# A change to a kernel

A Trainium2 kernel in raw Bass. Each change is traced through the code before it is run; then its result is given, and at the end why.

## The inputs

From the reference program:

~~~python
D_MODEL = 1024
BATCH = 1
SEQ = 256
DEPTH = 2
HEAD_DIM = 64
D_MIX = D_MODEL
RWKV_HEADS = (3 * D_MIX) // (8 * HEAD_DIM)
D_RWKV = RWKV_HEADS * HEAD_DIM
ATTN_HEADS = (3 * D_MIX) // (8 * HEAD_DIM)
D_ATTN = ATTN_HEADS * HEAD_DIM
D_CONV = D_MIX - D_RWKV - D_ATTN
DECAY_LORA = 32
ICLR_LORA = 32
GATE_LORA = 64
CONV_WIDTH = 31
DILATED_PATTERNS = ((128, 1), (512, 4), (2048, 16))
ATTN_BLOCK = 128
D_FF = 2816
NORM_EPS = 1e-6
RWKV_GN_EPS = 64e-5
CONV_LN_EPS = 1e-5
D_SHIFT = 3 * D_RWKV + DECAY_LORA + ICLR_LORA + GATE_LORA
D_IN = D_SHIFT + 3 * D_ATTN + 2 * D_CONV
DEPTH_2 = 1
D_MIX_2 = D_MODEL
ATTN_WIDTH = D_MIX_2 // 2
CONV_WIDTH_2 = D_MIX_2 // 4
POOL_WIDTH = D_MIX_2 - ATTN_WIDTH - CONV_WIDTH_2
N_ATTN_HEADS = ATTN_WIDTH // HEAD_DIM
POOL_WINDOWS = (2, 4, 8, 16)
N_POOL_GROUPS = len(POOL_WINDOWS)
POOL_GROUP = POOL_WIDTH // N_POOL_GROUPS
CONV_K = 3
MOBA_BLOCK = 256
MOBA_TOP_K = 3
NUM_BUCKETS = 32
MAX_DISTANCE = 1024
LN_EPS = 1e-5
NEG_INF = -1e30
def setup_inputs(seed=0):
    out = dict(first_inputs(seed))
    for name, value in second_inputs(seed + 1).items():
        if name != "x":
            out[name + "_2"] = value
    return out
def setup_inputs(seed=0):
    import zlib
    import numpy as np
    out = dict(_drawn_inputs(seed))
    spreads = {}
    factors = {'rwkv_w2': 4.036,
     'rwkv_k_k': 3.358,
     'rwkv_ln_b': 7.518,
     'attn_q_norm': 5.203,
     'attn_k_norm': 5.025,
     'conv_dw_b': 3.351,
     'conv_ln_b': 7.426,
     'ln1_g_2': 2.835}
    for name, (base, spread) in spreads.items():
        noise = np.random.default_rng([zlib.crc32(name.encode()), seed]).standard_normal(out[name].shape)
        drawn = base * np.exp(spread * noise) if base else spread * noise
        out[name] = __import__('jax').numpy.asarray(drawn.astype(out[name].dtype))
    for name, factor in factors.items():
        out[name] = (out[name] * factor).astype(out[name].dtype)
    return out
~~~

## The kernel

This version passes the check below. Parts that the changes do not touch are left out, as marked.

~~~python
from contextlib import ExitStack
import numpy as np
import concourse.bass as bass
from concourse import mybir
F32 = mybir.dt.float32
F32R = mybir.dt.float32r
ALU = mybir.AluOpType
ACT = mybir.ActivationFunctionType
AX = mybir.AxisListType.X
P = 128
SEQ, D, DEPTH = 256, 1024, 2
NT = SEQ // P
KC = D // P
# ... lines 14 to 19 left out
NH1, NH2 = 6, 8
# ... lines 21 to 31 left out
TILE2_SLOTS = ["up1", "down1", "gate0", "up0", "down0", "gate1", "up1", "down1", "gate0", "up0"]
OUT2_SLOTS = ["down0", "gate1", "up1", "down1"]
OUT2_PAIRS = (0, 2, 1, 3)
KINDS = ["gate", "up", "down"]
assert GROUPS == 11 and NCH == 23 and DEPTH == 2
R, K, V, LORA, AQ, AK, AV, CU, CG = 0, 3, 6, 9, 10, 13, 16, 19, 21
# ... lines 38 to 42 left out
    rows, at = {}, 0
# ... lines 44 to 50 left out
ROWS, NROWS = param_rows()
B_TAP2, B_BIAS, B_CONV, B_POOL, B_ROWS = 0, 44, 88, 94, 96
def constants():
# ... lines 54 to 61 left out
    parts = {
# ... lines 63 to 84 left out
    at, cols = 0, {}
# ... lines 86 to 94 left out
    hot = np.zeros((33, 384), np.float32)
    hot[bucket, np.arange(384)] = (d >= 0)
    hot[32] = np.where(d < 0, NEG, 0.0)
    heads = f(np.arange(12 * 64)[None, :] // 64 == np.arange(12)[:, None])
    return packed, cols, hot, heads
def chain_plan():
# ... lines 101 to 111 left out
    last = {}
# ... lines 113 to 143 left out
def build(nc, a, out):
    packed_cols = constants()[1]
    ctx = ExitStack()
    with ctx:
        def sb(name, shape):
            return ctx.enter_context(nc.sbuf_tensor(name, shape, F32))
# ... lines 150 to 152 left out
        used = {n: ctx.enter_context(nc.semaphore(f"used_{n}")) for n in KINDS}
# ... lines 154 to 161 left out
        tab_ones = ctx.enter_context(nc.semaphore("tab_ones"))
        tab_psum = ctx.enter_context(nc.semaphore("tab_psum"))
        tab_turned = ctx.enter_context(nc.semaphore("tab_turned"))
        biasrow_mm = ctx.enter_context(nc.semaphore("biasrow_mm"))
# ... lines 166 to 184 left out
        S = {n: ctx.enter_context(nc.semaphore(n)) for n in names}
        past = dict.fromkeys(names, 0)
# ... lines 187 to 195 left out
        row_now = sb("row_now", [P, P])
        par = sb("par", [P, P])
        lora_w = sb("lora_w", [P, 384])
        small = sb("small", [P, 96])
        hot = sb("hot", [33, 384])
# ... lines 201 to 203 left out
        hpair = ctx.enter_context(nc.sbuf_tensor("hT", [P, 2, KC, SEQ], F32R))
        hT = [hpair[:, i] for i in range(2)]
# ... lines 206 to 208 left out
        staged = {n: [over_work(f"{n}_{part}", 4096 * i + 2048 * j, 2048) for j, part in enumerate(("hi", "lo"))]
                  for i, n in enumerate(KINDS)}
        ffT = [over_work(f"ff_{part}", 12288 + 1024 * j, 2, 512) for j, part in enumerate(("hi", "lo"))]
        psum = [ctx.enter_context(nc.psum_tensor(f"bank{i}", [P, 512], F32)) for i in range(8)]
# ... lines 213 to 222 left out
        def const(name, parts=slice(0, P)):
            lo, hi = packed_cols[name]
            return cst[parts, lo:hi]
        ident, pairs, ones = const("ident"), const("pair"), const("ones")
# ... lines 227 to 240 left out
        gate, o = area(o, 3, SEQ)
# ... lines 242 to 251 left out
        SCALED_LAGS = (1, 2, 3, 4, 5)
        parts = [proj[:, K + 1:K + 3, 1:], proj[:, V:V + 2, 1:]]
# ... lines 254 to 288 left out
        tab, o = area(o, 64)
# ... lines 290 to 349 left out
        def last_kind(l, f):
            return "up" if (l, f) == (0, 1) else "gate"
        def ffn_fills(kind):
            return {"gate": GROUPS, "up": GROUPS, "down": GROUPS - 1, kind: GROUPS + 1}
# ... lines 354 to 361 left out
        def act_high(act, uses, sl, more=0, more_kind=0, kind=None, cols=2048):
            kind = kind or sl[:-1]
            act.wait_ge(loaded[sl], uses.now(sl, more) * 16)
            act.wait_ge(used[kind], uses.now(kind, more_kind))
            act.activation(staged[kind][0][:, 0:cols], slot[sl][:, 0:cols], ACT.Copy).then_inc(high[sl], 1)
        def dve_low(dve, uses, sl, more=0, kind=None, cols=2048):
            kind = kind or sl[:-1]
            dve.wait_ge(high[sl], uses.now(sl, more))
            dve.tensor_tensor(staged[kind][1][:, 0:cols], slot[sl][:, 0:cols], staged[kind][0][:, 0:cols].bitcast(F32),
                              ALU.subtract).then_inc(split[sl], 1)
        def tile_ready(pe, uses, sl, more=0):
            pe.wait_ge(split[sl], uses.now(sl, more) + 1)
        def products_done(eng, uses, kind, more=0):
            eng.wait_ge(used[kind], uses.now(kind, more) + 1)
        PASSES = ((0, 0), (0, 1), (1, 0))
        def product(pe, out_, lhs, rhs, first, last, **kw):
            for i, (l_, r_) in enumerate(PASSES):
                mm = pe.matmul(out_, lhs(l_), rhs(r_), start=first and i == 0, stop=last and i == 2, **kw)
            return mm
        def fill(sp, uses, name, src, more=0):
# ... lines 382 to 391 left out
        def sp_ffn(sp, uses, l, wg, g0, wu, u0, wd, last="gate"):
            def gu(g, par_, more=0):
                fill(sp, uses, f"gate{par_}", columns(wg, l, g * 256 + g0), more)
# ... lines 395 to 408 left out
            uses.ffn(last)
        def slots2_before(n):
            return TILE2_SLOTS[:n].count(TILE2_SLOTS[n])
        def kinds2_before(n):
            return [sl[:-1] for sl in TILE2_SLOTS[:n]].count(TILE2_SLOTS[n][:-1])
        def sp_tile2(sp, uses, n, w):
            fill(sp, uses, TILE2_SLOTS[n], columns(w, 0, STARTS2[n] * P), slots2_before(n))
# ... lines 416 to 431 left out
        def later(g):
            return not isinstance(g, int) or g >= 2
        def first_group(g, b):
            return isinstance(g, int) and g + b + past["summed"] == 0
        def opening(g):
# ... lines 437 to 459 stand in the diff
                            mm.then_inc(S["gu_mm"], 1)
                    mm.then_inc(used[name], 1)
            def gu(g, par_, more=0):
                if halves:
                    return wide(g, par_, more)
                if later(g):
                    pe.wait_ge(S["ff_ready"], g + (b - 1) + past["ff_ready"])
# ... lines 467 to 478 stand in the diff
                tile_ready(pe, uses, f"down{par_}", more)
                kind = last if final_ else "down"
                w = [t_[:, :].rearrange("p (c n) -> p c n", n=D) for t_ in staged[kind]]
                def part(j, t, h):
                    at = slice(j * SEQ + t * P, j * SEQ + (t + 1) * P)
                    return product(pe, psum[4 + 2 * t + h][:, :], lambda p_: ffT[p_][:, par_, at],
                                   lambda p_: w[p_][:, j, h * 512:(h + 1) * 512], first and j == 0,
                                   final_ and j == 1, skip_group_check=True)
                if final_:
                    for t, h in HALVES:
                        part(0, t, h)
                        mm = part(1, t, h)
                        if (t, h) != HALVES[-1]:
                            mm.then_inc(S["half_done"], 1)
                else:
                    for j in range(2):
                        for t, h in HALVES:
                            mm = part(j, t, h)
                mm.then_inc(used[kind], 1)
# ... lines 498 to 508 left out
            uses.ffn(last)
        def act_ahead(act, uses, slots=("gate0", "up0")):
            for sl in slots:
                act_high(act, uses, sl)
        def dve_ahead(dve, uses, slots=("gate0", "up0")):
            for sl in slots:
                dve_low(dve, uses, sl)
        def act_ffn(act, uses, f, last):
            b = f * GROUPS
            def low_half(g, q, j):
                if j == 0:
                    act.wait_ge(S["gu_mm"], g * 2 + (2 * b + q + 1) + past["gu_mm"])
                else:
                    products_done(act, uses, ("gate", "up")[q], g)
                if not first_group(g, b):
                    act.wait_ge(S["summed"], g * 4 + (4 * b + 2 * q + j - 3) + past["summed"])
                act.activation(low[:, q, j * SEQ:(j + 1) * SEQ], psum[2 * q + j][:, SEQ:], ACT.Copy)\
                   .then_inc(S["low_copied"], 1)
            def group(g, par_, more):
                low_half(g, 0, 0)
                low_half(g, 0, 1)
                if not final(g):
                    act_high(act, uses, f"gate{1 - par_}", more + par_, g + 1)
                low_half(g, 1, 0)
                low_half(g, 1, 1)
                if opening(g):
                    act_high(act, uses, f"up{1 - par_}", more + par_, g + 1)
                act.wait_ge(S["summed"], g * 4 + (4 * b + 2) + past["summed"])
# ... lines 537 to 539 left out
                if not final(g):
                    if not opening(g):
                        act_high(act, uses, f"up{1 - par_}", more + par_, g + 1)
                    act_high(act, uses, f"down{par_}", more, g)
                else:
                    act_high(act, uses, f"down{par_}", more, g + 1, last)
                if uses.layer + f == 0 and isinstance(g, int) and g == 1:
                    act_bias_row(act)
                if uses.layer + f == 1 and isinstance(g, int) and g < 2:
                    act_bias_out(act, 2 * uses.layer + g)
            over_groups(act, group)
            uses.ffn(last)
# ... lines 552 to 562 left out
        def dve_ffn(dve, uses, f, last):
            b = f * GROUPS
            def sum_half(g, q, j):
                dve.wait_ge(S["low_copied"], g * 4 + (4 * b + 2 * q + j + 1) + past["low_copied"])
                at = slice(j * SEQ, (j + 1) * SEQ)
                dve.tensor_tensor(whole[:, q, at], psum[2 * q + j][:, 0:SEQ], low[:, q, at], ALU.add)\
                   .then_inc(S["summed"], 1)
            def group(g, par_, more):
                if not first_group(g, b):
# ... lines 572 to 574 left out
                if not final(g):
                    dve_low(dve, uses, f"gate{1 - par_}", more + par_)
                sum_half(g, 1, 0)
                sum_half(g, 1, 1)
                if opening(g):
                    dve_low(dve, uses, f"up{1 - par_}", more + par_)
                dve.wait_ge(S["summed"], g * 4 + (4 * b + 4) + past["summed"])
                dve.wait_ge(S["silu_done"], g + (b + 1) + past["silu_done"])
                dve_hidden(dve, whole[:, 1, :], par_, g, b, uses)
                if not final(g) and not opening(g):
                    dve_low(dve, uses, f"up{1 - par_}", more + par_)
                dve_low(dve, uses, f"down{par_}", more, last if final(g) else "down")
            over_groups(dve, group)
            uses.ffn(last)
        def dve_residual(dve, uses, scale, kind, n, halves=HALVES):
            for t, h in halves:
# ... lines 591 to 614 left out
        def dve_norm(dve, n, t, link):
            dve.wait_ge(S["rms_root"], NT * n + t + 1 + past["rms_root"])
            link(dve.reciprocal(rstd[:, 6 + t:7 + t], rstd[:, 4 + t:5 + t]))
            for at in (slice(0, D),) if t == 0 else (slice(0, 512), slice(512, D)):
                dve.tensor_scalar(hN[:, t, at], x[:, t, at], rstd[:, 6 + t:7 + t], None, ALU.mult)\
                   .then_inc(S["normed"], 1)
        def idle_products(pe, n):
            for _ in range(n):
                pe.matmul(psum[0][:, 0:P], ident, ident, start=True, stop=True)
# ... lines 624 to 630 stand in the diff
            return psum[bank][:, half_ * SEQ + t * P:half_ * SEQ + (t + 1) * P]
        def pe_turn(pe, n, src, ready, busy=True):
            for t in range(NT):
                for c in TURN_ORDER if ready == "normed" else range(KC):
# ... lines 635 to 649 left out
                    mm = pe.transpose(turned_at(t, c, ready == "normed"), src[:, t, c * P:(c + 1) * P], ident)
# ... lines 651 to 654 left out
        def turned_parts(gain):
            step = 1 if gain else 2
            return [(c, step) for c in range(0, KC, step)]
        def turned_bank(c, step):
            if step == 1:
                bank, half_ = PLACES[c]
                return psum[bank][:, half_ * SEQ:(half_ + 1) * SEQ].rearrange("p (c n) -> p c n", c=1)
            return psum[4 + c // 2][:, (c % 2) * SEQ:(c % 2 + step) * SEQ].rearrange("p (c n) -> p c n", c=step)
        def h_ready(pe, n, c, gained):
            pe.wait_ge(S["h_low"], (KC * n + c + 1 if gained else 4 * n + c // 2 + 1) + past["h_low"])
        def act_turned(act, n, gain):
            for c, step in turned_parts(gain):
                if gain:
                    act.wait_ge(S["turned"], KC * n + (1, 2, 5, 6, 7, 8, 8, 8)[c] + past["turned"])
                    if c >= 6:
                        act.wait_ge(S["h_low"], KC * n + c - 3 + past["h_low"])
                else:
                    act.wait_ge(S["turned"], KC * n + c + 2 + past["turned"])
                act.activation(hT[0][:, c:c + step, :], turned_bank(c, step), ACT.Copy,
                               scale=col(gain, c) if gain else 1.0).then_inc(S["h_high"], 1)
        def dve_turned(dve, n, gain):
            parts = turned_parts(gain)
            for i, (c, step) in enumerate(parts):
                dve.wait_ge(S["h_high"], len(parts) * n + i + 1 + past["h_high"])
# ... lines 679 to 684 stand in the diff
                if n >= 3:
                    pe.wait_ge(S["proj_ready"], n - 2 + past["proj_ready"])
                tile_ready(pe, uses, TILE2_SLOTS[n], slots2_before(n))
# ... lines 688 to 695 stand in the diff
                mm.then_inc(used[TILE2_SLOTS[n][:-1]], 1)
        def act_tile2(act, uses, n):
            act_high(act, uses, TILE2_SLOTS[n], slots2_before(n), kinds2_before(n))
        def dve_tile2(dve, uses, n):
            dve_low(dve, uses, TILE2_SLOTS[n], slots2_before(n))
        def dve_evict2(dve, uses, n):
            products_done(dve, uses, TILE2_SLOTS[n][:-1], kinds2_before(n))
# ... lines 703 to 705 left out
        def after_tiles2():
            uses = Uses(SECOND)
            uses.each(TILE2_SLOTS)
            return uses
        def pe_out(pe, uses, k, ready, slots, pairs_, steps=range(2)):
            if 0 in steps:
                ready(k)
                tile_ready(pe, uses, slots[k], 0)
            w = [t_[:, :].rearrange("p (c n) -> p c n", n=D) for t_ in staged[slots[k][:-1]]]
            def part(j, t, h):
                c = 2 * pairs_[k] + j
                return product(pe, psum[4 + 2 * t + h][:, :], lambda p_: hT[p_][:, c, t * P:(t + 1) * P],
                               lambda p_: w[p_][:, j, h * 512:(h + 1) * 512], k == 0 and j == 0,
                               k == 3 and j == 1, skip_group_check=True)
            if k == 3:
                for t, h in HALVES:
                    part(0, t, h)
                    mm = part(1, t, h)
                    if (t, h) != HALVES[-1]:
                        mm.then_inc(S["half_done"], 1)
            else:
                for j in steps:
                    for t, h in HALVES:
                        mm = part(j, t, h)
            if 1 in steps:
                mm.then_inc(used[slots[k][:-1]], 1)
        def act_mixed(act, lo, hi):
            act.activation(hT[0][:, lo:hi, :], mix[:, lo:hi, :], ACT.Copy).then_inc(S["mix_high"], 1)
        def dve_mixed(dve, lo, hi):
            dve.tensor_tensor(hT[1][:, lo:hi, :], mix[:, lo:hi, :], hT[0][:, lo:hi, :].bitcast(F32),
                              ALU.subtract).then_inc(S["mix_low"], 1)
        def half(h):
            return slice(64 * (h % 2), 64 * (h % 2) + 64)
        class PeAttention:
# ... lines 740 to 750 left out
            def turn(self, h):
# ... lines 752 to 755 left out
                for i in range(3):
                    mm = pe.transpose(psum[self.b_turn[h % n]][:, i * P:(i + 1) * P],
                                      self.logit[:, h % 2, i * P:(i + 1) * P], ident)
# ... lines 759 to 818 left out
        def chunk(k):
            return slice(CHUNK * k, CHUNK * (k + 1))
        def head(h):
            return slice(64 * h, 64 * h + 64)
        def bank_pair(c):
            return c // 2, slice((c % 2) * SEQ, (c % 2 + 1) * SEQ)
        def three(first):
            return [(psum[first][:, :].rearrange("p (a b) -> p a b", a=2), slice(0, 2)),
                    (psum[first + 1][:, 0:SEQ].rearrange("p (a b) -> p a b", a=1), slice(2, 3))]
# ... lines 828 to 862 left out
        def tokens(t):
            return slice(t * P, (t + 1) * P)
        def by_chunk(t, c):
            return slice(t * 192 + c * CHUNK, t * 192 + (c + 1) * CHUNK)
        def parity(a_):
            return a_.rearrange("p c (t k n) -> p k t c n", t=NT, k=2)
        def pe_tile(pe, uses, n, n_norm, parts=(0, 1)):
            if n >= 3 and parts[0] == 0:
                m = n - 3
                if m < SHIFTED:
                    pe.wait_ge(S["shifted"], 2 * m + 2 + past["shifted"])
                else:
                    pe.wait_ge(S["copied"], m - SHIFTED + 1 + past["copied"])
# ... lines 876 to 887 stand in the diff
            def loras():
                lora_in_ = proj[:, LORA, 1:]
                for c in range(3):
                    b, cols_ = bank_pair(c)
# ... lines 892 to 896 left out
            def turn(i):
                w, t, bank = TURNS[i]
                for c in range(3):
# ... lines 900 to 905 left out
                    mm = pe.transpose(psum[bank][:, c * P:(c + 1) * P], src, ident)
                mm.then_inc(S["tok_mm"], 1)
            pe_tile(pe, uses, 0, n_norm)
            pe_tile(pe, uses, 1, n_norm)
# ... lines 910 to 912 left out
            pe_tile(pe, uses, 2, n_norm)
            pe_tile(pe, uses, 3, n_norm)
# ... lines 915 to 918 left out
            pe_tile(pe, uses, 4, n_norm)
            pe_tile(pe, uses, 5, n_norm)
            pe.wait_ge(S["kk_rows"], 1 + past["kk_rows"])
            pe.wait_ge(S["iclr_sig"], 3 + past["iclr_sig"])
            for c in range(3):
                for t in range(NT):
                    mm = pe.transpose(psum[6 + c // 2][:, (c % 2) * SEQ + t * P:(c % 2) * SEQ + (t + 1) * P],
                                      kkrows[:, 3 * t + c, :], ident)
            mm.then_inc(S["kk_spread"], 1)
            pe_tile(pe, uses, 6, n_norm)
            pe_tile(pe, uses, 7, n_norm)
# ... lines 930 to 932 left out
            pe_tile(pe, uses, 8, n_norm)
# ... lines 934 to 947 left out
            pe_tile(pe, uses, 9, n_norm)
            def mats_of(g):
                for pair in range(2):
                    for side in range(2):
                        for p in (4 * g + 2 * pair, 4 * g + 2 * pair + 1):
# ... lines 953 to 955 left out
                            at = slice(256 * pair + 128 * side, 256 * pair + 128 * (side + 1))
                            for k in range(2):
                                rows_ = slice(t * P + CHUNK * k, t * P + CHUNK * (k + 1))
# ... lines 959 to 969 left out
            pe_tile(pe, uses, 10, n_norm)
# ... lines 971 to 1039 left out
            def values_of(t):
                for h in range(NH1):
                    for k in range(2):
                        pe.matmul(psum[k][half(h), by_chunk(t, h // 2)], tok[3][chunk(k), t, head(h)],
                                  mats[chunk(k), prob(t, h), 3, :], start=(t == 0 and h < 2), stop=False,
                                  skip_group_check=True)
# ... lines 1046 to 1055 left out
            for ch in range(4):
                t, rows_ = ch // 2, chunk(ch % 2)
                if ch % 2 == 0:
                    pe.wait_ge(S["pav_done"], t + 1 + past["pav_done"])
                    for h in range(NH1):
                        for k in range(2):
                            mm = pe.matmul(psum[4 + t][chunk(k), head(h)], inv[chunk(k), prob(t, h), :],
                                           pav[chunk(k), t, head(h)], start=(h == 0), stop=True,
                                           skip_group_check=True)
# ... lines 1065 to 1072 left out
                if ch < 3:
# ... lines 1074 to 1082 left out
                    for pr in range(3):
                        at = slice(pr * P, (pr + 1) * P)
                        mm = pe.matmul(bank[:, at], tok[1][rows_, t, at], satok[rows_, t, at], start=False, stop=True,
                                       skip_group_check=True)
# ... lines 1087 to 1102 left out
            def out_unit(k, i):
# ... lines 1104 to 1110 left out
                if i == 7:
                    mm.then_inc(used[kind], 1)
# ... lines 1113 to 1154 left out
        def act_mix(act, uses):
# ... lines 1156 to 1185 left out
            for v, at in ((psum[3][:, :].rearrange("p (a b) -> p a b", a=2), slice(0, 2)),
                          (psum[5][:, SEQ:].rearrange("p (a b) -> p a b", a=1), slice(2, 3))):
                act.activation(gate[:, at, :], v, ACT.Copy).then_inc(S["gate_copied"], 1)
# ... lines 1189 to 1224 left out
            def scaled_lag(i):
                lag, part = SCALED_LAGS[i], parts[i % 4]
# ... lines 1227 to 1307 left out
        def dve_mix(dve, uses, link):
# ... lines 1309 to 1466 left out
            for k in range(2):
                dve.wait_ge(S["y_sq"], k + 1 + past["y_sq"])
                dve.tensor_tensor(yg[:, k, :].rearrange("p (t c n) -> p t c n", t=NT, c=3),
                                  psum[k][:, 0:384].rearrange("p (t c n) -> p t c n", t=NT, c=3), parity(gate)[:, k], mult)\
# ... lines 1471 to 1484 left out
            for k in range(2):
                dve.wait_ge(S["mix_high"], k + 2 + past["mix_high"])
                dve.tensor_tensor(parity(hT[1][:, 0:3, :])[:, k], parity(mix[:, 0:3, :])[:, k],
                                  parity(hT[0][:, 0:3, :])[:, k].bitcast(F32), sub).then_inc(S["mix_low"], 1)
# ... lines 1489 to 1497 left out
            dve_mixed(dve, 6, KC)
            uses.each(OUT_SLOTS)
        def pool_mixer(pool, link):
# ... lines 1501 to 1505 left out
            part, acc = proj[:, CG:CG + 2, 1:], mix[:, 6:8, :]
            def per_channel(name, i, n):
                at = ROWS[name] + 2 * i
                return par[:, at:at + 2].unsqueeze(2).broadcast_to([P, 2, n])
            link(pool.tensor_tensor(part, z, per_channel("conv_dw_w", CONV_W - 1, SEQ), mult))
            link(pool.tensor_tensor(acc, part, per_channel("conv_dw_b", 0, SEQ), add))
            for lag in range(1, CONV_W):
                n = SEQ - lag
                if lag in SCALED_LAGS:
                    i = SCALED_LAGS.index(lag)
                    pool.wait_ge(S["conv_part"], i + 1 + past["conv_part"])
                    pool.tensor_tensor(acc[:, :, lag:], acc[:, :, lag:], parts[i % 4][:, :, lag:], add)\
                        .then_inc(S["conv_added"], 1)
                    pool.wait_ge(S["conv_added"], i + 1 + past["conv_added"])
                else:
                    link(pool.tensor_tensor(part[:, :, lag:], z[:, :, 0:n],
                                            per_channel("conv_dw_w", CONV_W - 1 - lag, n), mult))
                    link(pool.tensor_tensor(acc[:, :, lag:], acc[:, :, lag:], part[:, :, lag:], add))
            pool.sem_inc(S["conv_acc"], 1)
            pool.wait_ge(S["cl_ready"], 1 + past["cl_ready"])
            pool.tensor_tensor(proj[:, CG:CG + 2, 1:], acc, acc, mult).then_inc(S["cl_sq"], 1)
        def dve_pick_gain(dve, l):
            dve.tensor_scalar(row_now[0:8, :], rows[0:8, bass.ds(l, 1), :].rearrange("p a b -> p (a b)"), 1.0, None,
# ... lines 1529 to 1535 stand in the diff
            one = lambda a_: a_.rearrange("p a b -> p (a b)")
            dve.tensor_scalar(row_now[0:NROWS, :], one(rows[0:NROWS, bass.ds(l, 1), :]), 1.0, None, ALU.mult)\
# ... lines 1538 to 1544 stand in the diff
            dve.tensor_tensor(gqk, col("attn_q_norm"), col("attn_k_norm"), ALU.mult).then_inc(S["mu_ready"], 1)
        ROW_SOURCES = [(ROWS[n], a[n].rearrange("l (r p) -> r l p", p=P)) for n in
                       ("norm_mix", "norm_ffn2", "shift_mu", "rwkv_w0", "rwkv_a0", "rwkv_k_k",
                        "rwkv_k_a", "rwkv_ln_w", "rwkv_ln_b", "conv_dw_b", "conv_ln_w", "conv_ln_b")]
        ROW_SOURCES += [(ROWS["rwkv_r_k"], a["rwkv_r_k"].rearrange("l (r h) p -> r l (h p)", h=2)),
# ... lines 1550 to 1592 left out
        def pe_second(pe, uses):
            pe.wait_ge(second_in, 16 * N_SECOND)
            pe.wait_ge(S["summed"], past["summed"])
            pe.transpose(psum[0][:, 0:88], rows2[0:88, 0, :], ident[0:88, 0:88])
            pe.transpose(psum[0][:, 128:128 + B_ROWS], rows2[0:B_ROWS, 1, :], ident[0:B_ROWS, 0:B_ROWS])\
              .then_inc(S["params_psum"], 1)
            pe_turn(pe, 0, x, "x_updated")
            pe.wait_ge(S["params_ready"], 1 + past["params_ready"])
            attention = PeAttention(pe, Q2, K2, avtok2, logit2, probT2, BANKS2)
            def tokens_of(k):
                if k:
                    pe.wait_ge(S["tok_copied"], 1 + past["tok_copied"])
                for t in range(NT):
                    for c in range(2):
                        mm = pe.transpose(psum[7][:, (2 * t + c) * P:(2 * t + c + 1) * P],
                                          proj[:, V2 + 2 * k + c, 1 + t * P:1 + (t + 1) * P], ident)
                mm.then_inc(S["tok_mm"], 1)
            def proj_done(n):
                pe.wait_ge(S["proj_ready"], n + past["proj_ready"])
            def ready(k):
                pe.wait_ge(S["mix_low"], k + 1 + past["mix_low"])
# ... lines 1614 to 1622 stand in the diff
            pe_tile2(pe, uses, 2, 1)
            attention.score(1)
            pe_tile2(pe, uses, 3, 0)
            proj_done(3)
            tokens_of(0)
            attention.turn(0)
            pe_tile2(pe, uses, 3, 1)
# ... lines 1630 to 1632 left out
            pe_tile2(pe, uses, 4, 0)
            attention.turn(1)
            pe_tile2(pe, uses, 4, 1)
            attention.value(1)
            attention.score(3)
            for n, h in ((5, 2), (6, 3)):
                pe_tile2(pe, uses, n, 0)
                attention.turn(h)
                pe_tile2(pe, uses, n, 1)
                attention.value(h)
            pe_tile2(pe, uses, 7, 0)
            proj_done(7)
            attention.score(4)
            pe_tile2(pe, uses, 7, 1)
            attention.score(5)
            pe_tile2(pe, uses, 8, 0)
# ... lines 1649 to 1651 left out
            pe_tile2(pe, uses, 8, 1)
# ... lines 1653 to 1655 left out
            pe_tile2(pe, uses, 9, 0)
            attention.turn(5)
            pe_tile2(pe, uses, 9, 1)
# ... lines 1659 to 1676 left out
            uses.each(TILE2_SLOTS)
            uses.each(OUT2_SLOTS)
            pe_turn(pe, 1, x, "ln")
            pe_ffn(pe, uses, 0, 1, gained=False, halves=False)
# ... lines 1681 to 1817 left out
        def dve_second(dve, uses, link):
# ... lines 1819 to 1823 left out
            dve.tensor_copy(par2c, psum[0][:, 216:224]).then_inc(S["params_ready"], 1)
# ... lines 1825 to 1915 left out
        def pool_second(pool, link):
# ... lines 1917 to 1920 left out
            pool.wait_ge(S["params_ready"], 1 + past["params_ready"])
# ... lines 1922 to 1925 left out
            part = proj[:, CC2:CC2 + 2, 1:]
# ... lines 1927 to 1933 left out
            p_ = proj[:, PI2:PI2 + 2, 1:]
# ... lines 1935 to 1945 left out
            pool.tensor_tensor(u, v, p_, ALU.subtract).then_inc(S["pool_ready"], 1)
# ... lines 1947 to 1950 left out
        def _(sp):
# ... lines 1952 to 1967 left out
            pitch = NH2 * 384
            sp.dma_start(bias2, bass.AP(scratch, P - 1, [[pitch - 1, P], [384, NH2], [1, 2 * P]])).then_inc(bias_in, 16)
            for n in range(6, 10):
                sp_tile2(sp, uses, n, a["w_in_2"])
            uses.each(TILE2_SLOTS)
# ... lines 1973 to 1975 left out
        def _(pool):
# ... lines 1977 to 1980 left out
            pool.memset(tab[32:33, 0:NH2], 1.0).then_inc(tab_ones, 1)
            load_rows(pool)
            link = Chain(pool, S["pool_link"])
            for l in range(DEPTH):
                layer_begins(l)
                pool.wait_ge(S["params_ready"], 1 + past["params_ready"])
# ... lines 1987 to 1990 left out
        def _(act):
            act.dma_start(cst[:, 0:P], a["consts"][:, 0:P]).then_inc(ident_in, 16)
            act.dma_start(rows[0:8, :, :], a["norm_ffn1"].rearrange("l (r p) -> r l p", p=P)).then_inc(gain_in, 16)
            act.dma_start(tab[0:NH2, 32:64], a["rel_bias_2"]).then_inc(tab_in, 16)
            act.dma_start(hot[:, :], a["hot"]).then_inc(tab_in, 16)
            act.wait_ge(setup_done, 1)
            for l in range(DEPTH):
# ... lines 1998 to 2005 left out
                act.wait_ge(S["gain_ready"], 1 + past["gain_ready"])
                act_turned(act, 0, "norm_ffn1")
                act_ahead(act, uses, ("up0",))
                act_ffn(act, uses, 0, "gate")
                act_ahead(act, uses, PROJ_SLOTS[:1])
                act_norm(act, 1)
                act.wait_ge(S["params_ready"], 1 + past["params_ready"])
# ... lines 2013 to 2020 left out
                act_ahead(act, uses, ("up0",))
# ... lines 2022 to 2025 left out
        def _(dve):
# ... lines 2027 to 2031 left out
            dve.tensor_copy(tab[0:32, 0:NH2], psum[0][0:32, 256:256 + NH2]).then_inc(tab_turned, 1)
            link = Chain(dve, S["dve_link"])
            for l in range(DEPTH):
# ... lines 2035 to 2037 left out
                if l:
                    dve_ahead(dve, uses, ("gate0",))
                    dve_residual(dve, uses, 0.5, last_kind(l - 1, 1), -1, HALVES[:3])
                dve_norm(dve, 0, 0, link)
                if l:
                    dve_residual(dve, uses, 0.5, last_kind(l - 1, 1), -1, HALVES[3:])
                dve_gain_turned(dve)
                dve_norm(dve, 0, 1, link)
# ... lines 2046 to 2055 stand in the diff
                dve_residual(dve, uses, 0.5, "gate", 0, HALVES[:3])
                dve_norm(dve, 1, 0, link)
                dve_residual(dve, uses, 0.5, "gate", 0, HALVES[3:])
                dve_rows_turned(dve)
                dve_norm(dve, 1, 1, link)
                dve_turned(dve, 1, "norm_mix")
                dve_ahead(dve, uses, PROJ_SLOTS[1:2])
                dve_mix(dve, uses, link)
                dve_ahead(dve, uses, ("gate0",))
# ... lines 2065 to 2069 left out
                dve_ahead(dve, uses, ("up0",))
# ... lines 2071 to 2074 left out
        def _(pe):
            for n in KINDS:
                pe.sem_inc(used[n], 1)
            pe.wait_ge(ident_in, 16)
            idle_products(pe, 8)
            pe.wait_ge(tab_in, 32)
            pe.transpose(psum[0][0:32, 256:256 + NH2], tab[0:NH2, 32:64], ident[0:NH2, 0:NH2]).then_inc(tab_psum, 1)
            for l in range(DEPTH):
                layer_begins(l)
                uses = Uses(l)
# ... lines 2085 to 2102 stand in the diff
                pe_turn(pe, 1, hN, "normed")
                pe_mix(pe, uses, 1, l)
                pe_turn(pe, 2, hN, "normed")
                pe_ffn(pe, uses, 1, 2, last_kind(l, 1))
            layer_begins(SECOND)
# ... lines 2108 to 2114 left out
def kernel(**inputs):
# ... lines 2116 to 2118 left out
    packed, _, hot, heads = constants()
    arrays = {f"in_{n}_dram": np.ascontiguousarray(inputs[n]) for n in INS}
    arrays["in_consts_dram"] = packed
    arrays["in_hot_dram"] = hot
    arrays["in_heads_dram"] = heads
    args = {n: nc.dram_tensor(f"in_{n}_dram", arrays[f"in_{n}_dram"].shape, F32, kind="ExternalInput").ap()
            for n in INS + ["consts", "hot", "heads"]}
# ... lines 2126 to 2129 left out
~~~

## The check

Each version is built for the chip and then run in the instruction-level simulator with its race detector on. The run must end, and the outputs must be finite and agree with the reference within bounds. A version can fail by a data race, a semaphore race, a deadlock, NaN or inf, wrong values, a read of memory that it has not written, or a refusal by the build. The simulator fills memory that was never written with NaN and refuses most reads of bytes that still belong to an earlier tile. The race detector takes semaphore waits and drains, with what follows from them, as order. Queue order serves between TensorE's matmuls and transposes, except in the row-tile case below; on another engine it does not order a compute instruction's write after an earlier compute instruction's read, whatever the distance. It also counts as data races, when nothing orders them, two engines on one PSUM bank and 32-partition quadrant, reads included; two matmuls from different row tiles of one tiling mode into one bank and quadrant; and two Pool instructions in which different Q7 cores both read or both write the same 16 partitions, the cores being counted from each operand's start partition. A wait on an engine's compute instruction covers its earlier compute instructions. Most reads of SBUF or PSUM bytes last written under another tensor's name are refused, padding included.

## Change 1, to the kernel above

~~~diff
--- before.py
+++ after.py
@@ -437,23 +437,43 @@
             return isinstance(g, int) and g == 0
         def final(g):
             return isinstance(g, int) and g == GROUPS - 1
-        def pe_ffn(pe, uses, f, n_norm, last="gate", gained=True, halves=True):
+        def pe_bias_row(pe):
+            pe.wait_ge(tab_ones, 1)
+            pe.matmul(psum[3][0:NH2, 0:384], tab[0:33, 0:NH2], hot[:, :], start=True, stop=True)\
+              .then_inc(biasrow_mm, 1)
+        def pe_ffn(pe, uses, f, n_norm, last="gate", gained=True, halves=True, between=None):
             b = f * GROUPS
             def wide(g, par_, more=0):
                 for q, name in enumerate(("gate", "up")):
                     tile_ready(pe, uses, f"{name}{par_}", more)
                     w = [t_[:, :].rearrange("p (c n) -> p c n", n=256) for t_ in staged[name]]
+                    if opening(g) and q == 0:
+                        if not first_group(g, b):
+                            pe.wait_ge(S["summed"], g * 4 + (4 * b - 2) + past["summed"])
+                        for c in range(KC):
+                            h_ready(pe, n_norm, c, gained)
+                            for j in range(2):
+                                pe.matmul(psum[j][:, :], w[0][:, c, j * P:(j + 1) * P], hpair[:, :, c, :],
+                                          start=c == 0, stop=False)
+                            for j in range(2):
+                                mm = pe.matmul(psum[j][:, 0:SEQ], w[1][:, c, j * P:(j + 1) * P], hT[0][:, c, :],
+                                               start=False, stop=c == KC - 1)
+                                if (c, j) == (KC - 1, 0):
+                                    mm.then_inc(S["gu_mm"], 1)
+                        mm.then_inc(used[name], 1)
+                        if between:
+                            between(pe)
+                        continue
                     for j in range(2):
                         if not first_group(g, b):
                             pe.wait_ge(S["summed"], g * 4 + (4 * b + 2 * q + j - 3) + past["summed"])
                         elif (q, j) == (1, 1):
                             pe.wait_ge(spread_ready, 1)
                         bank = psum[2 * q + j]
+                        at = slice(j * P, (j + 1) * P)
                         for c in range(KC):
-                            if isinstance(g, int) and g == 0 and name == "gate" and j == 0:
-                                h_ready(pe, n_norm, c, gained)
-                            at = slice(j * P, (j + 1) * P)
                             pe.matmul(bank[:, :], w[0][:, c, at], hpair[:, :, c, :], start=c == 0, stop=False)
+                        for c in range(KC):
                             mm = pe.matmul(bank[:, 0:SEQ], w[1][:, c, at], hT[0][:, c, :], start=False,
                                            stop=c == KC - 1)
                         if j == 0:
@@ -467,12 +487,14 @@
                 for name, bank in (("gate", psum[par_]), ("up", psum[2 + par_])):
                     tile_ready(pe, uses, f"{name}{par_}", more)
                     w = [t_[:, :].rearrange("p (c n) -> p c n", n=256) for t_ in staged[name]]
-                    for j in range(2):
-                        for c in range(KC):
-                            if isinstance(g, int) and g == 0 and name == "gate" and j == 0:
-                                h_ready(pe, n_norm, c, gained)
-                            mm = product(pe, bank[:, j * SEQ:(j + 1) * SEQ], lambda p_: w[p_][:, c, j * P:(j + 1) * P],
-                                         lambda p_: hT[p_][:, c, :], c == 0, c == KC - 1)
+                    by_c = opening(g) and name == "gate"
+                    for j, c in [(j, c) for c in range(KC) for j in range(2)] if by_c else \
+                            [(j, c) for j in range(2) for c in range(KC)]:
+                        if by_c and j == 0:
+                            h_ready(pe, n_norm, c, gained)
+                        mm = product(pe, bank[:, j * SEQ:(j + 1) * SEQ], lambda p_: w[p_][:, c, j * P:(j + 1) * P],
+                                     lambda p_: hT[p_][:, c, :], c == 0 and not (by_c and j), c == KC - 1,
+                                     skip_group_check=by_c)
                     mm.then_inc(used[name], 1)
             def down(g, par_, more=0, first=False, final_=False):
                 pe.wait_ge(S["ff_ready"], g + (b + 1) + past["ff_ready"])
@@ -624,7 +646,7 @@
         def keep_busy(pe, bank):
             pe.matmul(psum[bank][:, :], ident, cst[:, 0:512], start=True, stop=True)
             pe.matmul(psum[bank][:, 0:P], ident, cst[:, 0:P], start=True, stop=True)
-        PLACES = [(2, 0), (1, 0), (4, 0), (5, 0), (6, 0), (7, 0), (4, 1), (5, 1)]
+        PLACES = [(2, 0), (3, 0), (4, 0), (5, 0), (6, 0), (7, 0), (4, 1), (5, 1)]
         TURN_ORDER = (0, 1, 2, 3, 6, 7, 4, 5)
         def turned_at(t, c, own):
             bank, half_ = PLACES[c] if own else (4 + c // 2, c % 2)
@@ -679,6 +701,15 @@
                 dve.scalar_tensor_tensor(hT[1][:, c:c + step, :], turned_bank(c, step), col(gain, c) if gain else 1.0,
                                          hT[0][:, c:c + step, :].bitcast(F32),
                                          ALU.mult, ALU.subtract).then_inc(S["h_low"], 1)
+        def pe_tile2_first(pe, uses):
+            tile_ready(pe, uses, TILE2_SLOTS[0], 0)
+            w = [t_[:, :].rearrange("p (c n) -> p c n", n=256) for t_ in staged[TILE2_SLOTS[0][:-1]]]
+            for c in range(KC):
+                h_ready(pe, 0, c, False)
+                for i in range(2):
+                    mm = product(pe, psum[4][:, i * SEQ:(i + 1) * SEQ], lambda p_: w[p_][:, c, i * P:(i + 1) * P],
+                                 lambda p_: hT[p_][:, c, :], (c, i) == (0, 0), c == KC - 1, skip_group_check=True)
+            mm.then_inc(used[TILE2_SLOTS[0][:-1]], 1)
         def pe_tile2(pe, uses, n, part):
             bank = psum[4 + n % 3]
             if part == 0:
@@ -688,8 +719,6 @@
             w = [t_[:, :].rearrange("p (c n) -> p c n", n=256) for t_ in staged[TILE2_SLOTS[n][:-1]]]
             at = slice(part * P, (part + 1) * P)
             for c in range(KC):
-                if n == 0 and part == 0:
-                    h_ready(pe, 0, c, False)
                 mm = product(pe, bank[:, part * SEQ:(part + 1) * SEQ], lambda p_: w[p_][:, c, at],
                              lambda p_: hT[p_][:, c, :], c == 0, c == KC - 1)
             if part == 1:
@@ -876,12 +905,13 @@
             tile_ready(pe, uses, TILE_SLOTS[n], slots_before(n))
             width = P if n == LAST else 256
             w = [t_[:, 0:KC * width].rearrange("p (c n) -> p c n", n=width) for t_ in staged[tile_kind(n)]]
-            for i in parts:
-                for c in range(KC):
-                    if n == 0 and i == 0:
-                        h_ready(pe, n_norm, c, True)
-                    mm = product(pe, psum[n % 3][:, i * SEQ:(i + 1) * SEQ], lambda p_: w[p_][:, c, i * P:(i + 1) * P],
-                                 lambda p_: hT[p_][:, c, :], c == 0, c == KC - 1)
+            for i, c in [(i, c) for i in parts for c in range(KC)] if n else \
+                    [(i, c) for c in range(KC) for i in parts]:
+                if n == 0 and i == 0:
+                    h_ready(pe, n_norm, c, True)
+                mm = product(pe, psum[n % 3][:, i * SEQ:(i + 1) * SEQ], lambda p_: w[p_][:, c, i * P:(i + 1) * P],
+                             lambda p_: hT[p_][:, c, :], c == 0 and (i == 0 or n > 0), c == KC - 1,
+                             skip_group_check=n == 0)
             if n == LAST or parts[-1] == 1:
                 mm.then_inc(used[tile_kind(n)], 1)
         def pe_mix(pe, uses, n_norm, l):
@@ -1529,7 +1559,7 @@
                               ALU.mult).then_inc(S["gain_picked"], 1)
         def dve_gain_turned(dve):
             dve.wait_ge(S["gain_psum"], 1 + past["gain_psum"])
-            dve.tensor_copy(par[:, 0:8], psum[3][:, 0:8]).then_inc(S["gain_ready"], 1)
+            dve.tensor_copy(par[:, 0:8], psum[1][:, 0:8]).then_inc(S["gain_ready"], 1)
             dve.wait_ge(S["gain_ready"], 1 + past["gain_ready"])
         def dve_pick_rows(dve, l):
             dve.wait_ge(rows_in, 16 * N_ROW_DMAS)
@@ -1538,7 +1568,7 @@
                .then_inc(S["rows_picked"], 1)
         def dve_rows_turned(dve):
             dve.wait_ge(S["params_psum"], 1 + past["params_psum"])
-            dve.tensor_copy(par[:, 0:NROWS], psum[3][:, 0:NROWS]).then_inc(S["params_ready"], 1)
+            dve.tensor_copy(par[:, 0:NROWS], psum[1][:, 0:NROWS]).then_inc(S["params_ready"], 1)
             dve.wait_ge(S["params_ready"], 1 + past["params_ready"])
             at = ROWS["shift_mu"]
             dve.tensor_scalar(omm, par[:, at:at + 10], -1.0, 1.0, ALU.mult, ALU.add)
@@ -1614,9 +1644,9 @@
             def out_(k, steps=range(2)):
                 pe_out(pe, outs, k, ready, OUT2_SLOTS, OUT2_PAIRS, steps)
             outs = after_tiles2()
-            for n in range(2):
-                for part in range(2):
-                    pe_tile2(pe, uses, n, part)
+            pe_tile2_first(pe, uses)
+            for part in range(2):
+                pe_tile2(pe, uses, 1, part)
             pe_tile2(pe, uses, 2, 0)
             proj_done(2)
             attention.score(0)
@@ -2046,10 +2076,10 @@
                 if l == 0:
                     dve_ahead(dve, uses, ("gate0",))
                 dve_turned(dve, 0, "norm_ffn1")
+                dve_ahead(dve, uses, ("up0",))
                 if l == 0:
                     dve.wait_ge(biasrow_mm, 1)
                     dve.tensor_copy(spread, psum[3][0:NH2, 0:384]).then_inc(spread_ready, 1)
-                dve_ahead(dve, uses, ("up0",))
                 dve_ffn(dve, uses, 0, "gate")
                 dve_pick_rows(dve, l)
                 dve_ahead(dve, uses, PROJ_SLOTS[:1])
@@ -2085,18 +2115,14 @@
                 pe.wait_ge(S["gain_picked"], 1 + past["gain_picked"])
                 if l:
                     pe.wait_ge(S["summed"], past["summed"])
-                pe.transpose(psum[3][:, 0:8], row_now[0:8, :], ident[0:8, 0:8]).then_inc(S["gain_psum"], 1)
+                pe.transpose(psum[1][:, 0:8], row_now[0:8, :], ident[0:8, 0:8]).then_inc(S["gain_psum"], 1)
                 pe_turn(pe, 0, hN, "normed", busy=l > 0)
                 if l == 0:
                     pe.wait_ge(tab_turned, 1)
-                    pe.wait_ge(tab_ones, 1)
-                    pe.wait_ge(S["gain_ready"], 1)
-                    pe.matmul(psum[3][0:NH2, 0:384], tab[0:33, 0:NH2], hot[:, :], start=True, stop=True)\
-                      .then_inc(biasrow_mm, 1)
                     idle_products(pe, 7)
-                pe_ffn(pe, uses, 0, 0)
+                pe_ffn(pe, uses, 0, 0, between=pe_bias_row if l == 0 else None)
                 pe.wait_ge(S["rows_picked"], 1 + past["rows_picked"])
-                pe.transpose(psum[3][:, 0:NROWS], row_now[0:NROWS, :], ident[0:NROWS, 0:NROWS])\
+                pe.transpose(psum[1][:, 0:NROWS], row_now[0:NROWS, :], ident[0:NROWS, 0:NROWS])\
                   .then_inc(S["params_psum"], 1)
                 if l == 0:
                     pe.wait_ge(consts_in, 16)
~~~

### Trace

1. Hunks in diff order.
 - `pe_bias_row` is new: it waits `tab_ones`, does a matmul into `psum[3][0:NH2, 0:384]`, and increments `biasrow_mm`.
 - `pe_ffn` gains `between`. `wide` gets a branch for opening gate tiles: c outermost, banks 0 and 1. Other tiles run all wide products, then all narrow ones.
 - `gu` (`halves=False`): the opening gate tile runs c outermost with both j in one bank.
 - `PLACES[1]` moves from bank 1 to bank 3.
 - `pe_tile2_first` is new (bank 4), and `pe_tile2` loses its `h_ready`.
 - `pe_tile` n = 0: c outermost, bank 0.
 - `dve_gain_turned` and `dve_rows_turned` read bank 1 instead of 3.
 - `pe_second` calls the new function.
 - DVE: the `up0` split now precedes the `spread` copy.
 - PE main: the gain and params transposes go to bank 1; the bias matmul and the `gain_ready` wait leave this place.

2. Opening gate in `wide`, arithmetic. At c=0 the wide matmuls on `psum[0]` and `psum[1]` have start=True. They lie in two banks, so neither start clears the other's written bits. The narrow ones follow with start=False into columns 0:256, whose bits are set, so they add. Middle c=4: two wide, two narrow, all adding. c=7: wide j=0, wide j=1, narrow j=0, narrow j=1. Each bank holds hi·hi + lo·hi in columns 0:256 and hi·lo in 256:512, as `low` and `whole` expect. The regrouped loop for other tiles sums the same terms, and its first wide matmul sets every bit before any narrow one. The values are unchanged but for rounding.

3. Semaphores of that branch. ACT waits `gu_mm` at `g*2 + (2*b + q + 1)`, which is 1 for the first gate. The new code increments once, at (c,j) = (7,0), the last write of bank 0. ACT then reads bank 0 while PE writes the last narrow matmul in bank 1, a different bank. For j=1 ACT uses `products_done`, fed by `mm.then_inc(used[name], 1)` on (7,1). `continue` skips the common increments, so none is doubled.

4. Is the single `summed` wait enough to reuse both banks? It is `4*b - 2`. The old form for q=0, j=1 gives 4b+0+1-3 = 4b-2, the later of the two gate halves. With f=1, b=11 this is 42. Eleven groups make 44 sums, and the last group's gate halves are 41 and 42. For l=1, f=0 it is past-2, again the second gate half. Enough.

5. Bank 3 as home of c=1, at n=0. At l=0 nothing earlier in the printed program touches bank 3. At l=1 PE waits `S["summed"], past["summed"]` before the gain transpose and the turn, so all sums out of bank 3, with ACT's low copies before them, are done. At n=1 `rows_picked` comes from DVE after `dve_ffn`, hence after every sum. At n=2 bank 3 was used by the mixer, for instance ACT's `gate_copied` read. Those results feed `mix`, `hT` and the output products, and `normed` comes after those, so the data flow orders the reads before the turn. Some of the mixer's lines are left out, but each such read produces an operand of that chain.

6. Within the turn: c=0 lies in bank 2, c=1 in bank 3, and c=2..7 are unmoved. ACT's thresholds (1,2,5,6,7,8,8,8) wait for the partner of a shared bank: with `TURN_ORDER`, c=6 is fifth and c=7 is sixth. c=1 shares its bank with nobody, so threshold 2 suffices. ACT reading c=1 overlaps DVE reading c=0 in another bank.

7. Bank 1 for gain and params: can PE overwrite it before DVE reads? At n=0 the next printed write is the opening gate matmul for j=1, after `h_ready(c=0)`. `h_low` comes from `dve_turned`, issued after `dve_gain_turned`; a wait on an engine's compute instruction covers its earlier compute instructions. At n=1 the next write is `pe_tile` n=1 into `psum[1]`, after tile 0 waited for all `h_low`, and `dve_rows_turned` precedes `dve_turned(1)`. The bank given to `keep_busy` in `pe_turn` stands on lines left out. In the passing version bank 1 held c=1, bank 3 the parameters, and banks 2 and 4 to 7 the other pieces; the same seven banks are in use now, which leaves bank 0 as the natural choice.

8. The removed `gain_ready` wait protected bank 3 from the bias matmul while DVE read the gain. The gain is in bank 1 now. What protects bank 3 now is c=1 of the turn: `between(pe)` runs after all eight `h_ready` waits, so ACT's and DVE's reads of bank 3 are over. The operands: `tab[0:32]` by `tab_turned` (wait kept in the main program), row 32 by `tab_ones`, `hot` by `tab_in` 32. All are written and waited for.

9. Bias, spread and `up0`: is there a cycle? PE does gate0, bias (`biasrow_mm`), then waits split[up0]. DVE does `dve_turned`, then splits up0, which needs ACT's `high`; ACT needs only the load and `used["up"]`, begun at 1 by `pe.sem_inc`. Then DVE waits `biasrow_mm`, already reachable from gate0 alone, and increments `spread_ready`. PE's up j=1 waits `spread_ready` under `(q, j) == (1, 1)` before overwriting bank 3. There is no cycle: up j=0 uses bank 2, whose c=0 piece was consumed. `between` is passed only for l=0 and acts only at `opening(g)`; the calls of `gu` are left out, but the old `h_ready` hung on the same g=0 test.

10. Two halves in one bank with c outermost (`gu`, `pe_tile` n=0, `pe_tile2_first`). The hazard is the PSUM page of the Trainium skill's: a second start in the bank clears the first group's bits, and its next add overwrites. Here only (c=0, half 0, pass 0) has start=True. For half 1 at c=0 the bits are clear, so pass (0,0) overwrites and the next two add. c=3 adds in both. c=7 sets stop on half 0 while half 1 still runs; stop changes nothing on the data and `skip_group_check` is on. This is that page's first idiom, with disjoint columns. In `gu`, `not (by_c and j)` gives start at j=0 only; in `pe_tile`, `(i == 0 or n > 0)` does, and n>0 keeps the old order and starts.

11. `pe_tile2_first` writes bank 4, where transposed c=0 and c=1 lie. `h_ready(pe, 0, 0, False)` waits `h_low` 1; the parts have step 2, so that one increment covers both pieces of bank 4. Next c=2 and 3 lie in bank 5, read while PE writes bank 4. Tile 1 writes bank 5 after every `h_ready`. `used["up"]` rises once on the last product, as part 1 did. `pe_tile2` is called with n=0 no more in the printed calls, so the removed wait is not missed.

12. `pe_tile` n=0 has default parts (0,1), waits `h_ready` at i=0 for each c, and i=1 of the same c follows it in queue order. It writes bank 0, away from the pieces in 2 to 7. The last mm is (i=1, c=7), where `used` rises.

13. Row tiles: the 8-row and `NROWS`-row transposes and the 33-row bias matmul each meet full-array products in their bank, separated by DVE's read and a wait on it (`h_low`, `spread_ready`). No two row tiles of one mode meet.

14. Weighing: no fault was found. The riskiest new access is the bias matmul into bank 3 after the c=1 piece, with the `gain_ready` wait gone; `h_ready(pe, n_norm, c, gained)` for all c closes it before, and `spread_ready` after. The residue is the hidden `keep_busy` bank and the mixer's unseen readers of bank 3. The forecast is a pass.

Verdict before the run: it passes the check (chance of passing: 87 in 100).

### Result

The version passed the check. It also gave the right result on a Trainium2 chip.

## Why change 1 passed

A near version failed with a data race:

~~~text
PsumBankConflict: PSUM bank conflict (core 0): PE WRITE(bank1) and the earlier Activation READ(bank1) both use PSUM bank 1, partitions 0-31, and nothing orders them: the earlier instruction is Activation instruction #17 and engine PE is only synchronized with Activation instructions through #16.
Prior Instruction I-1022 : ACT Activation wait:S[turned]>=2 out=[dt.float32r@hT_set+256:[[4096, 128], [1, 256]]] in=[dt.float32@bank1_set:[[512, 128], [1, 256]], 0, dt.float32@par_set+1:[[128, 128], [1, 1]], 0] func=ActivationFunctionType.Copy  update:S[h_high]++1
[cut]
~~~

From that version to this one (the hunks that bear on the fault; one other is left out):

~~~diff
--- before.py
+++ after.py
@@ -438,5 +438,9 @@
         def final(g):
             return isinstance(g, int) and g == GROUPS - 1
-        def pe_ffn(pe, uses, f, n_norm, last="gate", gained=True, halves=True):
+        def pe_bias_row(pe):
+            pe.wait_ge(tab_ones, 1)
+            pe.matmul(psum[3][0:NH2, 0:384], tab[0:33, 0:NH2], hot[:, :], start=True, stop=True)\
+              .then_inc(biasrow_mm, 1)
+        def pe_ffn(pe, uses, f, n_norm, last="gate", gained=True, halves=True, between=None):
             b = f * GROUPS
             def wide(g, par_, more=0):
@@ -458,4 +462,6 @@
                                     mm.then_inc(S["gu_mm"], 1)
                         mm.then_inc(used[name], 1)
+                        if between:
+                            between(pe)
                         continue
                     for j in range(2):
@@ -641,5 +647,5 @@
             pe.matmul(psum[bank][:, :], ident, cst[:, 0:512], start=True, stop=True)
             pe.matmul(psum[bank][:, 0:P], ident, cst[:, 0:P], start=True, stop=True)
-        PLACES = [(2, 0), (1, 0), (4, 0), (5, 0), (6, 0), (7, 0), (4, 1), (5, 1)]
+        PLACES = [(2, 0), (3, 0), (4, 0), (5, 0), (6, 0), (7, 0), (4, 1), (5, 1)]
         TURN_ORDER = (0, 1, 2, 3, 6, 7, 4, 5)
         def turned_at(t, c, own):
@@ -1554,5 +1560,5 @@
         def dve_gain_turned(dve):
             dve.wait_ge(S["gain_psum"], 1 + past["gain_psum"])
-            dve.tensor_copy(par[:, 0:8], psum[3][:, 0:8]).then_inc(S["gain_ready"], 1)
+            dve.tensor_copy(par[:, 0:8], psum[1][:, 0:8]).then_inc(S["gain_ready"], 1)
             dve.wait_ge(S["gain_ready"], 1 + past["gain_ready"])
         def dve_pick_rows(dve, l):
@@ -1563,5 +1569,5 @@
         def dve_rows_turned(dve):
             dve.wait_ge(S["params_psum"], 1 + past["params_psum"])
-            dve.tensor_copy(par[:, 0:NROWS], psum[3][:, 0:NROWS]).then_inc(S["params_ready"], 1)
+            dve.tensor_copy(par[:, 0:NROWS], psum[1][:, 0:NROWS]).then_inc(S["params_ready"], 1)
             dve.wait_ge(S["params_ready"], 1 + past["params_ready"])
             at = ROWS["shift_mu"]
@@ -2110,16 +2116,12 @@
                 if l:
                     pe.wait_ge(S["summed"], past["summed"])
-                pe.transpose(psum[3][:, 0:8], row_now[0:8, :], ident[0:8, 0:8]).then_inc(S["gain_psum"], 1)
+                pe.transpose(psum[1][:, 0:8], row_now[0:8, :], ident[0:8, 0:8]).then_inc(S["gain_psum"], 1)
                 pe_turn(pe, 0, hN, "normed", busy=l > 0)
                 if l == 0:
                     pe.wait_ge(tab_turned, 1)
-                    pe.wait_ge(tab_ones, 1)
-                    pe.wait_ge(S["gain_ready"], 1)
-                    pe.matmul(psum[3][0:NH2, 0:384], tab[0:33, 0:NH2], hot[:, :], start=True, stop=True)\
-                      .then_inc(biasrow_mm, 1)
                     idle_products(pe, 7)
-                pe_ffn(pe, uses, 0, 0)
+                pe_ffn(pe, uses, 0, 0, between=pe_bias_row if l == 0 else None)
                 pe.wait_ge(S["rows_picked"], 1 + past["rows_picked"])
-                pe.transpose(psum[3][:, 0:NROWS], row_now[0:NROWS, :], ident[0:NROWS, 0:NROWS])\
+                pe.transpose(psum[1][:, 0:NROWS], row_now[0:NROWS, :], ident[0:NROWS, 0:NROWS])\
                   .then_inc(S["params_psum"], 1)
                 if l == 0:
~~~

The easiest break is in the opening gate tile of `wide`. With c outermost, `pe.matmul(psum[j][:, :], ...)` writes banks 0 and 1 after only `h_ready(pe, n_norm, 0, gained)`, while later pieces of the turned input are still unread. Neither bank may hold such a piece. `PLACES = [(2, 0), (3, 0), ...]` keeps that right by placing pieces only in banks 2 to 7.

The near version had this branch with `PLACES[1]` still `(1, 0)`. Its message shows ACT waiting `S[turned]>=2`, reading bank 1 with gain `par_set+1` into `hT_set+256`: piece c=1. PE was ordered only through ACT #16, while this read is #17. The PE instruction is cut; it is likely the j=1 wide matmul at c=0.

The message states the rule: two engines on one PSUM bank and overlapping partitions need an order. The PSUM page gives the same hazard per bank and quadrant.

Bank 3 was taken, so the gain and parameter transposes swapped into bank 1. Their DVE reads precede the `h_low` increments PE waits for. The bias matmul moved behind `between(pe)`, after all eight `h_ready` waits, so piece c=1 has been read. `spread_ready` guards bank 3 until its copy.

In the kernel before the change, j=0 ran over every c before j=1 touched bank 1.

The trace in hindsight. Steps 7 and 8 carry most of the forecast: `h_low` orders the reads of bank 1 before the gate matmul, and eight `h_ready` waits precede the bias matmul in bank 3. Step 5 covers the new home of c=1. The gap is that no step says outright why c=1 had to leave bank 1: the new branch writes that bank after the c=0 wait alone. Steps 11 and 12 make the like argument, but for `pe_tile2_first` and `pe_tile`. Step 7 rested on the left-out bank of `keep_busy`, guessed as bank 0, and step 5 partly on left-out mixer lines. The passing run settles both for the checker, without showing which bank `keep_busy` uses. The chip result is separate evidence of a right output.

To carry over. When a loop is reordered so that a matmul opens a second PSUM bank after the first piece's wait, check that no piece still unread by another engine lies in that bank, and follow whatever is displaced to free it.
